# A change to a kernel

A Trainium2 kernel in raw Bass. Each change is traced through the code before it is run; then its result is given, and at the end why.

## The inputs

From the reference program:

~~~python
D_MODEL = 1024
BATCH = 1
SEQ = 256
DEPTH = 2
CHUNK = 64
N_MIXERS = 3
ROPE_THETA = 500000.0
EPS = 1e-6
NEG = -1e30
SWA_HEADS = 16
SWA_KV_HEADS = 2
SWA_HEAD_DIM = 64
SWA_WINDOW = 128
SWA_WINDOW_CHUNKS = SWA_WINDOW // CHUNK
SWA_ROT_DIM = SWA_HEAD_DIM // 4
SWA_QKV_DIM = (SWA_HEADS + 2 * SWA_KV_HEADS) * SWA_HEAD_DIM
SSM_D_INNER = 2 * D_MODEL
SSM_HEAD_DIM = 64
SSM_HEADS = SSM_D_INNER // SSM_HEAD_DIM
SSM_GROUPS = 8
SSM_STATE = 128
SSM_CONV = 4
SSM_BLOCK = CHUNK
SSM_CONV_DIM = SSM_D_INNER + 2 * SSM_GROUPS * SSM_STATE
SSM_IN_DIM = SSM_D_INNER + SSM_CONV_DIM + SSM_HEADS
MLA_HEADS = 16
MLA_Q_RANK = 768
MLA_KV_RANK = 256
MLA_NOPE_DIM = 64
MLA_ROPE_DIM = 32
MLA_V_DIM = 64
MLA_Q_BLOCK = 128
MLA_DOWN_DIM = MLA_Q_RANK + MLA_KV_RANK + MLA_ROPE_DIM
D_FF = 3584
N_EXPERTS = 8
TOP_K = 2
kernel_name = 'hybrid_swa_ssd_mla_moe_trunk'
~~~

The reference program's inputs, by name, type and shape:

~~~text
x: float32 [1, 256, 1024]
positions: int32 [1, 256]
ln_mix: float32 [2, 1024]
ln_ffn: float32 [2, 1024]
ln_final: float32 [1024]
swa_w_qkv: float32 [1, 1024, 1280]
swa_b_qkv: float32 [1, 1280]
swa_sinks: float32 [1, 16]
swa_w_o: float32 [1, 1024, 1024]
ssm_w_in: float32 [1, 1024, 6176]
ssm_conv_w: float32 [1, 4, 4096]
ssm_conv_b: float32 [1, 4096]
ssm_dt_bias: float32 [1, 32]
ssm_a_log: float32 [1, 32]
ssm_d: float32 [1, 32]
ssm_norm: float32 [1, 2048]
ssm_w_out: float32 [1, 2048, 1024]
mla_w_down: float32 [0, 1024, 1056]
mla_q_norm: float32 [0, 768]
mla_kv_norm: float32 [0, 256]
mla_w_uq: float32 [0, 768, 1536]
mla_w_ukv: float32 [0, 256, 2048]
mla_w_o: float32 [0, 1024, 1024]
ffn_w_gu: float32 [1, 1024, 7168]
ffn_w_down: float32 [1, 3584, 1024]
moe_w_router: float32 [1, 1024, 8]
moe_w_gu: float32 [1, 8, 1024, 7168]
moe_w_down: float32 [1, 8, 3584, 1024]
~~~

## The kernel

This version passes the check below. Parts that the changes do not touch are left out, as marked.

~~~python
import math
from contextlib import ExitStack
import numpy as np
import concourse.bass as bass
from concourse import mybir
ALU = mybir.AluOpType
ACT = mybir.ActivationFunctionType
F32 = mybir.dt.float32
F32R = mybir.dt.float32r
I32 = mybir.dt.int32
AXX = mybir.AxisListType.X
P = 128
T = 256
TT = T // P
D = 1024
KD = D // P
EPS = 1e-6
CH = 64
HEADS, KV, HD = 16, 2, 64
PAIRS = HEADS // 2
QKV = (HEADS + 2 * KV) * HD
# ... lines 22 to 26 left out
NJ = FF // 512
WIDE = [2] * (NJ // 2) + [NJ % 2]
FIRST = [8 * j for j in range(len(WIDE))]
ALIGN = 512
DI = 2 * D
KI = DI // P
G, REP, N = 8, 4, 128
SH = G * REP
CONV = 4
CT = (DI + 2 * G * N) // P
E = 8
# ... lines 38 to 43 stand in the diff
          ssm_w_in, ssm_conv_w, ssm_conv_b, ssm_dt_bias, ssm_a_log, ssm_d, ssm_norm, ssm_w_out,
          ffn_w_gu, ffn_w_down, moe_w_router, moe_w_gu, moe_w_down, out):
    ctx = ExitStack()
    def sb(name, shape, dt=F32):
        align = ALIGN if math.prod(shape[1:]) >= ALIGN // 4 else 32
        return ctx.enter_context(nc.sbuf_tensor(name, shape, dt, align_bytes=align))
    def sem(name):
        return ctx.enter_context(nc.semaphore(name))
    with ctx:
# ... lines 53 to 78 left out
        GR0, SO0, MOE0 = Z0 + 8, Z0 + 8 + 2 * G, Z0 + 8 + 2 * G + KI // 2
# ... lines 80 to 83 left out
        slot_loaded = [sem(f"slot_loaded{r}") for r in range(RING)]
        hi_ready = sem("hi_ready")
        lo_ready = sem("lo_ready")
        chunk_used = sem("chunk_used")
        def loads_until(n):
            return sum(16 * len(stream[m]) for m in range(n % RING, n + 1, RING))
        slot_base = [loads_until(MOE0 - RING + r) for r in range(RING)]
# ... lines 91 to 94 left out
        xs = sb("xs", [P, TT, D])
        hT = sb("hT", [P, KD, T])
        hT_hi = sb("hT_hi", [P, KD, T], F32R)
        hT_lo = sb("hT_lo", [P, KD, T], F32R)
        ident = sb("ident", [P, P])
        tri = sb("tri", [P, P])
        tri_lt = sb("tri_lt", [P, P])
        ones = sb("ones", [P, P])
        first_slot = sb("first_slot", [P, TT, E])
        jlt = sb("jlt", [P, E, E])
        invf = sb("invf", [P, NF])
        vT = sb("vT", [P, P])
# ... lines 107 to 110 left out
        alog = sb("alog", [P, SH])
        dsk = sb("dsk", [P, SH])
        dtw = sb("dtw", [P, KD, SH])
        rw = sb("rw", [P, KD, E])
# ... lines 115 to 120 stand in the diff
        acol = dts[:, 10:12].rearrange("p a b -> p (a b)")
        root_table = sb("root_table", [P, 5])
        zeros = sb("zeros", [P, 512])
        choice = sb("choice", [P, 2, TT, E])
        by_choice = sb("by_choice", [P, 2, TT, E])
# ... lines 126 to 132 stand in the diff
            with ExitStack() as held:
                return [held.enter_context(nc.sbuf_tensor(name, [P, *s[0]], s[1], align_bytes=ALIGN))[:]
                        for name, s in shapes.items()]
        qkv, kd, qT, kT, vmid, prob, pT, oT_hi = phase(
# ... lines 137 to 150 left out
        XC = xs[:].rearrange("p t (a b) -> p (t a b)", b=T).rearrange("p (s a b) -> p s a b", s=2, b=T)
        yT_hi, yT_lo = phase(yT_hi=((KI, T), F32R), yT_lo=((KI, T), F32R))
        sq_sums = rt[:, 10].rearrange("p (t g) -> p t g", t=TT)
        m_sg, m_hh, m_hT_hi, m_hT_lo, xgT_hi, xgT_lo, xg, yg, gain_row, cmp8 = phase(
# ... lines 155 to 161 stand in the diff
            gu, q = (c // 4 % 2, c % 4) if c < 24 else (c // 2 % 2, c % 2)
            return k * q, k, gu * FF + c // 8 * 1024, n
        def place_of(head):
            return (head % 2) * PAIRS + head // 2
        x_loaded, pos_loaded, vec_loaded, bc_loaded, bias_loaded, dtw_loaded = map(
            sem, ("x_loaded", "pos_loaded", "vec_loaded", "bc_loaded", "bias_loaded", "dtw_loaded"))
        const_ready, vec_T, vec_sb = map(sem, ("const_ready", "vec_T", "vec_sb"))
        sq_done, var_done, sqrt_done, xs_done, xT_mm, hT_done, h_done = map(
            sem, ("sq_done", "var_done", "sqrt_done", "xs_done", "xT_mm", "hT_done", "h_done"))
        angle_done, trig_done, qkv_mm, qkv_sb, rope_done, qkT_mm, qkT_sb, s_mm, sm_sub, sm_exp = map(
            sem, ("angle_done", "trig_done", "qkv_mm", "qkv_sb", "rope_done", "qkT_mm", "qkT_sb", "s_mm",
                  "sm_sub", "sm_exp"))
        p_ready, pT_mm, pT_sb, o_mm, o_sb, wo_mm = map(
            sem, ("p_ready", "pT_mm", "pT_sb", "o_mm", "o_sb", "wo_mm"))
        f_gate, f_up, f_silu, f_h, f_T, f_Tsb = map(
            sem, ("f_gate", "f_up", "f_silu", "f_h", "f_T", "f_Tsb"))
        c_dt, c_nabs, c_e, c_u1, c_ln, c_ea, c_dtA, c_acol, c_z, c_zs = map(
            sem, ("c_dt", "c_nabs", "c_e", "c_u1", "c_ln", "c_ea", "c_dtA", "c_acol", "c_z", "c_zs"))
        c_proj, c_u, c_pad, c_conv, c_xc, c_xT, c_cb, c_abc, c_xd, c_arg, c_exp, c_m, c_y, c_yadd = map(
            sem, ("c_proj", "c_u", "c_pad", "c_conv", "c_xc", "c_xT", "c_cb", "c_abc", "c_xd", "c_arg",
                  "c_exp", "c_m", "c_y", "c_yadd"))
        c_gated, c_sq, c_var, c_sqrt, c_yT, c_yTsb = map(
# ... lines 184 to 189 stand in the diff
            sem, ("m_silu", "m_h", "m_T", "m_This", "m_Tsb", "m_y", "m_ysb", "y_stored", "y_got_in"))
        y_free, zeros_ready, rows_cleared = map(sem, ("y_free", "zeros_ready", "rows_cleared"))
        out_ready, out_stored = map(sem, ("out_ready", "out_stored"))
        ffn_gain_loaded, gain_loaded = map(sem, ("ffn_gain_loaded", "gain_loaded"))
        hT_his, hT_los, o_los, f_This, c_yThi = map(sem, ("hT_his", "hT_los", "o_los", "f_This", "c_yThi"))
        block = ctx.enter_context(nc.Block())
        @block.sync
        def _(sp):
            for a, src in ((0, ln_mix), (16, ln_ffn), (32, ssm_norm), (48, ssm_conv_b)):
                rows = src.rearrange("l (k p) -> (l k) p", p=P)
                sp.dma_start(vecs[a:a + rows.shape[0], :], rows).then_inc(vec_loaded, 16)
# ... lines 201 to 213 left out
            def experts_chunks(at, e, a, b):
                for c in range(a, b):
                    sp.wait_ge(lo_ready, at * LAYER_CHUNKS + (MOE0 + c - RING + 1))
                    if c < 4 * NJ:
                        k0, k, a, n = gu_chunk(c)
                        src = block_of(moe_w_gu[0, e], k0, k, a, n)
                    else:
                        n = D
                        src = block_of(moe_w_down[0, e], 2 * (c - 4 * NJ), 2, 0, D)
                    dst = ring[:, c % RING, :].rearrange("p (k n) -> p k n", n=n)
# ... lines 224 to 239 stand in the diff
            pool_e.memset(zeros[:], 0.0).then_inc(zeros_ready, 1)
            pool_e.memset(tri[:], 1.0)
            pool_e.memset(tri_lt[:], 1.0)
            pool_e.memset(ones[:], 1.0)
# ... lines 244 to 246 left out
            pool_e.iota(first_slot[:], [[0, TT], [P, E]], base=0, channel_multiplier=0,
                        allow_small_or_imprecise_dtypes=True)
            pool_e.drain()
# ... lines 250 to 257 left out
            pool_e.drain()
            pool_e.memset(root_table[:], 0.0).then_inc(const_ready, 1)
            for dst, src in ((sinks_in, swa_sinks), (dtb, ssm_dt_bias), (alog, ssm_a_log), (dsk, ssm_d)):
                pool_e.dma_start(dst[:], src[0].partition_broadcast(P)).then_inc(bc_loaded, 16)
            pool_e.dma_start(rw[:], moe_w_router[0].rearrange("(k p) e -> p k e", p=P)).then_inc(bc_loaded, 16)
# ... lines 263 to 275 stand in the diff
                for i in range(2):
# ... lines 277 to 291 stand in the diff
        def _(act):
            act.dma_start(h[:], x[0].rearrange("(t p) d -> p t d", p=P)).then_inc(x_loaded, 16)
            def load_roots(q):
                act.activation(root_table[:, q:q + 1], ones[:, q:q + 1], ACT.Sqrt)
            def norm(q, ready, counts):
                load_roots(q)
                for t in range(TT):
                    act.wait_ge(ready, counts[t])
                    act.activation(xs[:, t, :], h[:, t, :], ACT.Square,
                                   accum_out=st[:, q, t:t + 1]).then_inc(sq_done, 1)
                act.wait_ge(var_done, q + 1)
                act.activation(st[:, q, 4:6], st[:, q, 2:4], ACT.Sqrt).then_inc(sqrt_done, 1)
# ... lines 304 to 313 left out
            def norm_hi(q):
                for i in range(4):
                    act.wait_ge(hT_done, 4 * q + i + 1)
                    part = (slice(None), slice((i % 2) * 4, (i % 2) * 4 + 4), slice((i // 2) * P, (i // 2 + 1) * P))
# ... lines 318 to 392 left out
            for s in range(G + 3):
# ... lines 394 to 426 left out
                if g >= 0:
                    act.wait_ge(c_yT, g + 1)
                    for t in range(TT):
                        act.activation(sq_out[:, t], y[:, g, t], ACT.Square,
                                       accum_out=sq_sums[:, t, g:g + 1]).then_inc(c_sq, 1)
                    for k in range(2):
                        act.activation(yT_hi[:, 2 * g + k], bank[7][:, k * T:(k + 1) * T], ACT.Copy,
                                       scale=vT[:, 32 + 2 * g + k:33 + 2 * g + k]).then_inc(c_yThi, 1)
# ... lines 435 to 437 left out
            act.dma_start(gain_row, ln_ffn[1].partition_broadcast(P)).then_inc(ffn_gain_loaded, 16)
            act.wait_ge(c_var, 1)
            act.activation(st[:, 4, 4:6], st[:, 4, 2:4], ACT.Sqrt).then_inc(c_sqrt, 1)
            def ahead_e(at, a, b):
                for c in range(a, b):
                    act.wait_ge(slot_loaded[c % RING], at * (LAYER_CHUNKS // RING * 16)
                                + (slot_base[c % RING] + 16 * (c // RING + 1)))
# ... lines 445 to 469 stand in the diff
                                   ACT.Copy).then_inc(m_This, 1)
                for j, wide in enumerate(WIDE):
                    up = FIRST[j] + 2 * wide
                    ahead_e(it, max(FIRST[j] + 3, AHEAD), up + 3)
                    for i in range(wide):
                        act.wait_ge(chunk_used, it * LAYER_CHUNKS + (MOE0 + up))
                        if j >= 1:
                            act.wait_ge(m_h, it * NJ + (2 * j - 2 + i + 1))
                        act.activation(m_sg[:, i], bank[i][:], ACT.Silu).then_inc(m_silu, 1)
                    ahead_e(it, up + 3, up + 4)
                    if j >= 1:
                        m_hi(2 * j - 2)
# ... lines 482 to 492 stand in the diff
                    if i == 0:
                        act.wait_ge(y_free, it + 1)
# ... lines 495 to 504 stand in the diff
        def _(pe):
            def product(o, stat, mov, start, stop):
# ... lines 507 to 509 left out
            def part(pair, *at):
# ... lines 511 to 518 left out
            def norm_T(q):
                for t in range(TT):
                    pe.wait_ge(xs_done, 2 * q + t + 1)
                    for k in range(KD):
                        ins = pe.transpose(bank[4 + 2 * t + k // 4][:, (k % 4) * P:(k % 4 + 1) * P],
                                           xs[:, t, k * P:(k + 1) * P], ident[:])
                        if k % 4 == 3:
                            ins.then_inc(xT_mm, 1)
# ... lines 527 to 619 left out
            def times_rows(n, stat, c, k_tiles, tiles=range(TT)):
                have(n + c)
                wv = chunk(n + c, D)
                for k in range(2):
                    for t in tiles:
                        for i in range(2):
                            ins = product(bank[2 * t + i][:], part(stat, 2 * c + k, slice(t * P, (t + 1) * P)),
                                          part(wv, k, slice(512 * i, 512 * (i + 1))), c == 0 and k == 0,
# ... lines 628 to 633 stand in the diff
                times_rows(FDN0, (f_hT_hi, f_hT_lo), c, KF)
            norm_T(2)
            pe.wait_ge(hT_done, 12)
# ... lines 637 to 651 left out
            pe.matmul(bank[7][:, 2 * SH:3 * SH], ones[:], dtA[:, 0, :], start=True, stop=True).then_inc(c_acol, 1)
            pe.wait_ge(c_zs, 8)
            def y_transposes(g):
# ... lines 655 to 657 left out
                for k in range(2):
                    for t in range(TT):
                        ins = pe.transpose(bank[7][:, k * T + t * P:k * T + (t + 1) * P],
                                           y[:, g, t, k * P:(k + 1) * P], ident[:])
# ... lines 662 to 668 stand in the diff
                        pe.wait_ge(c_u, 2 * s)
                    for half in range(2):
# ... lines 671 to 722 left out
                if s == G:
                    pe.wait_ge(c_xd, 2 * G)
                    for c in range(3):
                        out_product(c, (1,))
# ... lines 727 to 759 stand in the diff
                    pe.wait_ge(m_h, it * NJ + (f + 1))
                    if f >= 2:
                        pe.wait_ge(m_Tsb, it * NJ + (f - 1))
# ... lines 763 to 766 left out
                pe.wait_ge(xg_lo, it * 2 + 2)
                for j, wide in enumerate(WIDE):
                    chunks, k_tiles = 2 * wide, 4 // wide
                    for gu in range(2):
                        if j >= 1:
                            pe.wait_ge((m_silu, m_h)[gu], it * NJ + 2 * j)
                        for q in range(chunks):
# ... lines 774 to 776 left out
                            for i in range(wide):
                                for k in range(k_tiles):
                                    ins = product(bank[2 * gu + i][:], part((xgT_hi, xgT_lo), k_tiles * q + k),
                                                  part(wv, k, slice(512 * i, 512 * (i + 1))), q == 0 and k == 0,
                                                  q == chunks - 1 and k == k_tiles - 1)
                            ins.then_inc(chunk_used, 1)
                        if gu == 0 and j >= 1:
# ... lines 784 to 790 stand in the diff
                        m_transposes(NJ - 1)
                    have_e(4 * NJ + c)
                    wv = chunk(4 * NJ + c, D)
                    pe.wait_ge(m_Tsb, it * NJ + (c // 2 + 1))
                    for k in range(2):
                        for i in range(2):
                            ins = product(bank[6 + i][:], part((m_hT_hi, m_hT_lo), 2 * c + k),
                                          part(wv, k, slice(512 * i, 512 * (i + 1))), c == 0 and k == 0,
                                          c == 2 * NJ - 1 and k == 1)
# ... lines 800 to 810 stand in the diff
                dve.tensor_tensor(u, i, i, ALU.mult)
                dve.drain()
# ... lines 813 to 819 left out
            def norm(q, gain_at):
                dve.wait_ge(sq_done, 2 * q + 2)
                i = root(q, D, st[:, q], var_done, sqrt_done, 1, q + 1)
                for t in range(TT):
                    dve.tensor_scalar(xs[:, t, :], h[:, t, :], i[:, t:t + 1], None, ALU.mult).then_inc(xs_done, 1)
                for t in range(TT):
                    for k in (0, 4):
                        dve.wait_ge(xT_mm, 4 * q + 2 * t + k // 4 + 1)
                        dve.tensor_tensor(hT[:, k:k + 4, t * P:(t + 1) * P],
                                          bank[4 + 2 * t + k // 4][:].rearrange("p (a b) -> p a b", b=P),
                                          vT[:, gain_at + k:gain_at + k + 4].unsqueeze(2).to_broadcast([P, 4, P]),
                                          ALU.mult).then_inc(hT_done, 1)
                        if q < 3 and (t, k) != (0, 0):
                            norm_lo(q, 2 * t + k // 4 - 1)
                if q < 3:
                    norm_lo(q, 3)
            def norm_lo(q, i):
                dve.wait_ge(hT_his, 4 * q + i + 1)
                part = (slice(None), slice((i % 2) * 4, (i % 2) * 4 + 4), slice((i // 2) * P, (i // 2 + 1) * P))
# ... lines 839 to 869 left out
            for bits in (5, 13, 21, 60):
                part = float(np.float32(left)) if bits == 60 else math.floor(left * 2.0 ** bits) / 2.0 ** bits
# ... lines 872 to 874 left out
                src = trig[:, 2]
# ... lines 876 to 882 left out
            for t in range(TT):
# ... lines 884 to 897 left out
                src = qkv[(1 - t) * CH:(2 - t) * CH, t, (HEADS + KV) * HD:QKV]
                ins = dve.tensor_copy(vmid[(1 - t) * CH:(2 - t) * CH, :], src)
                ins.then_inc(rope_done, 1)
                dve.drain()
            scale = HD ** -0.5
# ... lines 903 to 908 stand in the diff
                for i in range(4):
                    dve.tensor_reduce(sm[:, t, 0, 4 * i:4 * i + 4],
                                      bank[4 * t + i][:].rearrange("p (a b) -> p a b", b=P), AXX, ALU.max)
# ... lines 912 to 932 left out
            for t in range(TT):
                for i in range(2):
                    dve.wait_ge(o_sb, 2 * t + i + 1)
                    part = (slice(None), slice(4 * i, 4 * i + 4), slice(t * P, (t + 1) * P))
# ... lines 937 to 1013 left out
            for s in range(G + 3):
# ... lines 1015 to 1068 left out
                if g >= 0:
                    dve.wait_ge(c_sq, 2 * (g + 1))
                    dve.wait_ge(c_yThi, 2 * g + 2)
                    for k in range(2):
                        dve.scalar_tensor_tensor(yT_lo[:, 2 * g + k], bank[7][:, k * T:(k + 1) * T],
                                                 vT[:, 32 + 2 * g + k:33 + 2 * g + k],
                                                 yT_hi[:, 2 * g + k].bitcast(F32), ALU.mult,
                                                 ALU.subtract).then_inc(c_yTsb, 1)
# ... lines 1077 to 1080 left out
            def ahead_e(at, a, b):
                for c in range(a, b):
                    dve.wait_ge(hi_ready, at * LAYER_CHUNKS + (MOE0 + c + 1))
# ... lines 1084 to 1105 stand in the diff
            dve.tensor_tensor(c[0], lj, le, ALU.is_gt)
            dve.tensor_tensor(c[1], lj, le, ALU.is_equal)
            dve.drain()
            dve.tensor_tensor(c[1], c[1], jlt[:].unsqueeze(1).to_broadcast([P, TT, E, E]), ALU.mult)
            dve.drain()
            dve.tensor_tensor(c[0], c[0], c[1], ALU.add)
            dve.drain()
# ... lines 1113 to 1161 stand in the diff
                                      bank[4 + f % 2][:].rearrange("p (a b) -> p a b", b=P),
                                      m_hT_hi[:, 4 * f:4 * f + 4, :].bitcast(F32), ALU.subtract).then_inc(m_Tsb, 1)
                def hidden(j):
                    for i in range(WIDE[j]):
                        f = 2 * j + i
                        dve.wait_ge(chunk_used, it * LAYER_CHUNKS + (MOE0 + FIRST[j] + 4 * WIDE[j]))
                        dve.wait_ge(m_silu, it * NJ + (f + 1))
                        if f >= 2:
                            dve.wait_ge(m_T, it * NJ + (f - 1))
                        dve.tensor_tensor(m_hh[:, i], m_sg[:, i], bank[2 + i][:], ALU.mult).then_inc(m_h, 1)
                for j, wide in enumerate(WIDE):
                    up = FIRST[j] + 2 * wide
                    if j >= 1:
                        hidden(j - 1)
                    ahead_e(it, FIRST[j] + 3, up + 3)
# ... lines 1177 to 1198 stand in the diff
            for t in range(TT):
                dve.scalar_tensor_tensor(xs[:, t], h[:, t], i[:, t:t + 1], gain_row, ALU.mult,
                                         ALU.mult).then_inc(out_ready, 1)
# ... lines 1202 to 1217 left out
~~~

## The check

Each version is built for the chip and then run in the instruction-level simulator with its race detector on. The run must end, and the outputs must be finite and agree with the reference within bounds. A version can fail by a data race, a semaphore race, a deadlock, NaN or inf, wrong values, a read of memory that it has not written, or a refusal by the build. The simulator fills memory that was never written with NaN and refuses most reads of bytes that still belong to an earlier tile.

## Change 1, to the kernel above

~~~diff
--- before.py
+++ after.py
@@ -38,6 +38,7 @@
 RING = 6
 SPLIT = 3
 AHEAD = 3
+FAR = 4096.0
 SLOT = 2048
 LAYER_CHUNKS = 6 * NJ
 def build(nc, x, positions, ln_mix, ln_ffn, ln_final, swa_w_qkv, swa_b_qkv, swa_sinks, swa_w_o,
@@ -115,6 +116,7 @@
         pos_i = sb("pos_i", [P, TT], I32)
         st = sb("st", [P, 5, 8])
         trig = sb("trig", [P, 4, TT, 2 * NF])
+        column = trig[:].rearrange("p a t f -> p (a t f)")
         sm = sb("sm", [P, TT, 4, HEADS])
         dts = sb("dts", [P, 12, 2 * SH])
         rt = sb("rt", [P, 16, TT * E])
@@ -126,7 +128,7 @@
         gates = sb("gates", [P, 2, TT])
         slots = sb("slots", [P, 2, TT])
         slots_i = sb("slots_i", [P, 2, TT], I32)
-        passes_i = sb("passes_i", [P, 1], I32)
+        last_i = sb("last_i", [P, 1], I32)
         xg_rows = nc.dram_tensor("xg_rows", (2 * E + 2, P, D), F32).ap()
         y_rows = nc.dram_tensor("y_rows", (2 * E, P, D), F32).ap()
         def phase(**shapes):
@@ -155,7 +157,9 @@
             m_sg=((2, 512), F32), m_hh=((2, 512), F32), m_hT_hi=((KF, P), F32R), m_hT_lo=((KF, P), F32R),
             xgT_hi=((KD, P), F32R), xgT_lo=((KD, P), F32R), xg=((D,), F32), yg=((D,), F32),
             gain_row=((D,), F32), cmp8=((2, TT, E * E), F32))
-        y_got, = phase(y_got=((2, TT, D), F32))
+        sel_first, logits_T = m_sg[:, 0, 0:T].rearrange("p (t s) -> p t s", t=TT), m_sg[0:E, 1, 0:T]
+        sel_last = cmp8[:].rearrange("p a t j -> p (a t j)").rearrange("p (t s) -> p t s", t=TT)
+        sel_last_T = zeros[:, 0:T].rearrange("p (t s) -> p t s", t=TT)
         bank = [ctx.enter_context(nc.psum_tensor(f"bank{i}", [P, 512], F32)) for i in range(8)]
         def gu_chunk(c):
             k, n = (2, 1024) if c < 24 else (4, 512)
@@ -184,6 +188,11 @@
             sem, ("c_gated", "c_sq", "c_var", "c_sqrt", "c_yT", "c_yTsb"))
         r_logit, r_max, r_exp, r_sel, r_cnt, r_passes, r_slots = map(
             sem, ("r_logit", "r_max", "r_exp", "r_sel", "r_cnt", "r_passes", "r_slots"))
+        rwg_ready, column_ready, so_first, raw_T, r_mm, r_sb, sel_ready, first_mm, first_hi = map(
+            sem, ("rwg_ready", "column_ready", "so_first", "raw_T", "r_mm", "r_sb", "sel_ready", "first_mm", "first_hi"))
+        last_ready, last_T, last_sb, y_left, y_right, back_mm, h_final, sq_final, y_added = map(
+            sem, ("last_ready", "last_T", "last_sb", "y_left", "y_right", "back_mm", "h_final", "sq_final",
+                  "y_added"))
         rows_ready, rows_sent, xg_loaded, xg_T, xg_hi, xg_lo = map(
             sem, ("rows_ready", "rows_sent", "xg_loaded", "xg_T", "xg_hi", "xg_lo"))
         m_silu, m_h, m_T, m_This, m_Tsb, m_y, m_ysb, y_stored, y_got_in = map(
@@ -224,16 +233,21 @@
                     sp.dma_start(dst, src).then_inc(slot_loaded[c % RING], 16)
             experts_chunks(0, 0, 0, RING)
             sp.wait_ge(r_passes, 1)
-            passes = sp.value_load(passes_i[0:1, 0:1], min_val=E, max_val=2 * E)
-            with sp.Fori(0, passes, E) as first:
+            last = sp.value_load(last_i[0:1, 0:1], min_val=E - 1, max_val=2 * E - 1)
+            with sp.Fori(0, last, E) as first:
                 with sp.Fori(0, E - 1) as e:
                     experts_chunks(first + e, e, RING, LAYER_CHUNKS)
                     experts_chunks(first + e + 1, e + 1, 0, RING)
                 experts_chunks(first + (E - 1), E - 1, RING, LAYER_CHUNKS)
                 experts_chunks(first + E, 0, 0, RING)
-            sp.wait_ge(out_ready, TT)
-            sp.dma_start(out[0].rearrange("(t p) d -> p t d", p=P), xs[:]).then_inc(out_stored, 16)
-            sp.wait_ge(out_stored, 16)
+            for r in range(RING):
+                sp.wait_ge(slot_loaded[r], last * (LAYER_CHUNKS // RING * 16)
+                           + (slot_base[r] + LAYER_CHUNKS // RING * 16 + 16))
+            sp.wait_ge(xg_loaded, last * 16 + 16)
+            for t in range(TT):
+                sp.wait_ge(out_ready, t + 1)
+                sp.dma_start(out[0, t * P:(t + 1) * P], xs[:, t]).then_inc(out_stored, 16)
+            sp.wait_ge(out_stored, 16 * TT)
         @block.gpsimd
         def _(pool_e):
             pool_e.memset(ident[:], 0.0)
@@ -263,13 +277,15 @@
             pool_e.dma_start(dtw[:], block_of(ssm_w_in[0], 0, KD, C0 + G * N, SH)).then_inc(dtw_loaded, 16)
             pool_e.wait_ge(zeros_ready, 1)
             pool_e.wait_ge(f_gate, 1)
+            pool_e.iota(column, [[1, P]], base=-int(FAR), channel_multiplier=0,
+                        allow_small_or_imprecise_dtypes=True).then_inc(column_ready, 1)
             for i in range(2 * E + 2):
                 for a in range(2):
                     pool_e.dma_start(xg_rows[i][:, 512 * a:512 * (a + 1)], zeros[:]).then_inc(rows_cleared, 16)
-            for i in range(E, 2 * E):
+            for i in range(E - 1, 2 * E):
                 for a in range(2):
                     pool_e.dma_start(y_rows[i][:, 512 * a:512 * (a + 1)], zeros[:]).then_inc(rows_cleared, 16)
-            pool_e.wait_ge(rows_cleared, 2 * (3 * E + 2) * 16)
+            pool_e.wait_ge(rows_cleared, 2 * (3 * E + 3) * 16)
             pool_e.wait_ge(rows_ready, TT)
             pool_e.wait_ge(r_slots, 1)
             for t in range(TT):
@@ -277,15 +293,19 @@
                     pool_e.indirect_dma_start(xg_rows.rearrange("i p d -> (i p) d"),
                                               bass.IndirectOffsetOnAxis(slots_i[:, i, t:t + 1], 0),
                                               xs[:, t], None).then_inc(rows_sent, 16)
+            pool_e.wait_ge(rows_sent, 16 * 2 * TT)
+            pool_e.dma_start(xg, xg_rows[1]).then_inc(xg_loaded, 16)
             pool_e.wait_ge(r_passes, 1)
-            passes = pool_e.value_load(passes_i[0:1, 0:1], min_val=E, max_val=2 * E)
+            last = pool_e.value_load(last_i[0:1, 0:1], min_val=E - 1, max_val=2 * E - 1)
             pool_e.sem_inc(y_free, 1)
-            with pool_e.Fori(0, passes) as it:
+            with pool_e.Fori(0, last) as it:
                 pool_e.wait_ge(y_stored, it * 16 + 16)
                 pool_e.sem_inc(y_free, 1)
-            for t in range(TT):
-                for i in range(2):
-                    pool_e.indirect_dma_start(y_got[:, i, t], None, y_rows.rearrange("i p d -> (i p) d"),
+            for i in range(2):
+                if i == 1:
+                    pool_e.wait_ge(y_added, TT)
+                for t in range(TT):
+                    pool_e.indirect_dma_start(xs[:, t], None, y_rows.rearrange("i p d -> (i p) d"),
                                               bass.IndirectOffsetOnAxis(slots_i[:, i, t:t + 1], 0)
                                               ).then_inc(y_got_in, 16)
         @block.scalar
@@ -445,25 +465,33 @@
                     act.wait_ge(chunk_used, at * LAYER_CHUNKS + (MOE0 + c - SPLIT + 1))
                     act.activation(w_hi[:, c % SPLIT], ring[:, c % RING], ACT.Copy).then_inc(hi_ready, 1)
             ahead_e(0, 0, 2)
-            norm(3, h_done, (10, 12))
+            load_roots(3)
+            for i in range(4):
+                act.wait_ge(xT_mm, 12 + i + 1)
+                part = (slice(None), slice((i % 2) * 4, (i % 2) * 4 + 4), slice((i // 2) * P, (i // 2 + 1) * P))
+                act.activation(hT[part], bank[4 + i][:].rearrange("p (a b) -> p a b", b=P), ACT.Copy).then_inc(raw_T, 1)
+            act.wait_ge(var_done, 4)
+            act.activation(st[:, 3, 4:6], st[:, 3, 2:4], ACT.Sqrt).then_inc(sqrt_done, 1)
+            act.wait_ge(r_mm, 1)
+            act.activation(logits_T, bank[0][0:E, 0:T], ACT.Copy).then_inc(r_sb, 1)
+            for k in range(KD):
+                act.wait_ge(first_mm, k + 1)
+                act.activation(xgT_hi[:, k], bank[2 + k // 4][:, (k % 4) * P:(k % 4 + 1) * P], ACT.Copy,
+                               scale=vT[:, 24 + k:25 + k]).then_inc(first_hi, 1)
+            ahead_e(0, 2, AHEAD)
             act.wait_ge(r_max, 1)
             act.activation(rt[:, 2], rt[:, 1], ACT.Exp).then_inc(r_exp, 1)
             act.wait_ge(rows_ready, TT)
             act.dma_start(gain_row, ln_final.partition_broadcast(P)).then_inc(gain_loaded, 16)
-            ahead_e(0, 2, AHEAD)
             act.wait_ge(r_passes, 1)
-            passes = act.value_load(passes_i[0:1, 0:1], min_val=E, max_val=2 * E)
-            def rows_split(at):
+            last = act.value_load(last_i[0:1, 0:1], min_val=E - 1, max_val=2 * E - 1)
+            def rows_split(it):
                 for i in range(2):
-                    act.wait_ge(xg_T, at * 2 + (i + 1))
+                    act.wait_ge(xg_T, it * 2 + (i + 1))
                     act.activation(xgT_hi[:, 4 * i:4 * i + 4], bank[i][:].rearrange("p (a b) -> p a b", b=P),
                                    ACT.Copy).then_inc(xg_hi, 1)
-            act.wait_ge(rows_sent, 16 * 2 * TT)
-            act.dma_start(xg, xg_rows[0]).then_inc(xg_loaded, 16)
-            rows_split(0)
-            act.dma_start(xg, xg_rows[1]).then_inc(xg_loaded, 16)
             act.sem_inc(m_ysb, 2)
-            with act.Fori(0, passes) as it:
+            def expert(it, is_last):
                 def m_hi(f):
                     act.wait_ge(m_T, it * NJ + (f + 1))
                     act.activation(m_hT_hi[:, 4 * f:4 * f + 4, :], bank[4 + f % 2][:].rearrange("p (a b) -> p a b", b=P),
@@ -482,11 +510,23 @@
                         m_hi(2 * j - 1)
                     ahead_e(it, up + 4, up + 2 * wide + 3)
                 c = 4 * NJ + 3
-                rows_split(it + 1)
+                if is_last:
+                    act.wait_ge(last_T, 1)
+                    act.activation(sel_last_T, bank[0][:, 0:T].rearrange("p (t s) -> p t s", t=TT), ACT.Copy
+                                   ).then_inc(last_sb, 1)
+                else:
+                    rows_split(it)
                 ahead_e(it, c, c + 4)
                 m_hi(NJ - 1)
-                act.dma_start(xg, xg_rows[it + 2]).then_inc(xg_loaded, 16)
+                if not is_last:
+                    act.dma_start(xg, xg_rows[it + 2]).then_inc(xg_loaded, 16)
                 ahead_e(it, c + 4, LAYER_CHUNKS)
+                if is_last:
+                    load_roots(4)
+                    act.wait_ge(m_y, it + 1)
+                    act.wait_ge(y_free, it + 1)
+                    act.activation(yg[:, 0:512], bank[6][:], ACT.Copy).then_inc(y_left, 1)
+                    return
                 ahead_e(it + 1, 0, AHEAD)
                 for i in range(2):
                     act.wait_ge(*((m_y, it + 1), (chunk_used, it * LAYER_CHUNKS + (MOE0 + LAYER_CHUNKS)))[i])
@@ -495,10 +535,14 @@
                     act.activation(yg[:, 512 * i:512 * (i + 1)], bank[6 + i][:], ACT.Copy).then_inc(m_ysb, 1)
                 act.wait_ge(m_ysb, it * 2 + 4)
                 act.dma_start(y_rows[it], yg).then_inc(y_stored, 16)
-            for r in range(AHEAD, RING):
-                act.wait_ge(slot_loaded[r], passes * (LAYER_CHUNKS // RING * 16) + (slot_base[r] + 16))
-            act.wait_ge(xg_loaded, passes * 16 + 32)
-            load_roots(4)
+            with act.Fori(0, last) as it:
+                expert(it, False)
+            expert(last, True)
+            for n in range(2):
+                for t in range(TT):
+                    act.wait_ge(h_final, 2 * n + t + 1)
+                    act.activation(xs[:, t, 512 * n:512 * (n + 1)], h[:, t, 512 * n:512 * (n + 1)], ACT.Square,
+                                   accum_out=rt[:, 12, 2 * n + t:2 * n + t + 1]).then_inc(sq_final, 1)
             act.wait_ge(var_done, 5)
             act.activation(st[:, 4, 4:6], st[:, 4, 2:4], ACT.Sqrt).then_inc(sqrt_done, 1)
         @block.tensor
@@ -628,6 +672,7 @@
                                           c == k_tiles // 2 - 1 and k == 1)
                 if tiles[-1] == TT - 1:
                     ins.then_inc(chunk_used, 1)
+                return ins
             for c in range(KF // 2):
                 if c % 2 == 0:
                     pe.wait_ge(f_Tsb, 2 * (c // 2 + 1))
@@ -662,7 +707,7 @@
                 ins.then_inc(c_yT, 1)
             def out_product(c, tiles=range(TT)):
                 pe.wait_ge(c_yTsb, 2 * c + 2)
-                times_rows(SO0, (yT_hi, yT_lo), c, KI, tiles)
+                return times_rows(SO0, (yT_hi, yT_lo), c, KI, tiles)
             for s in range(G + 2):
                 if s < G:
                     if s >= 1:
@@ -727,33 +772,53 @@
             for c in (3, 4):
                 out_product(c)
             y_transposes(G - 1)
-            for c in (5, 6, 7):
+            for c in (5, 6):
                 out_product(c)
-            norm_T(3)
-            pe.wait_ge(hT_done, 16)
-            pe.wait_ge(bc_loaded, 5 * 16)
+            out_product(7, (0,)).then_inc(so_first, 1)
+            out_product(7, (1,))
             for t in range(TT):
                 for k in range(KD):
-                    ins = pe.matmul(bank[0][:, t * E:(t + 1) * E], hT[:, k, t * P:(t + 1) * P], rw[:, k, :],
+                    if k % 4 == 0:
+                        pe.wait_ge(h_done, 8 + 2 * t + k // 4 + 1)
+                    ins = pe.transpose(bank[4 + 2 * t + k // 4][:, (k % 4) * P:(k % 4 + 1) * P],
+                                       h[:, t, k * P:(k + 1) * P], ident[:])
+                    if k % 4 == 3:
+                        ins.then_inc(xT_mm, 1)
+            pe.wait_ge(rwg_ready, 1)
+            for t in range(TT):
+                for k in range(KD):
+                    if k % 4 == 0:
+                        pe.wait_ge(raw_T, 2 * t + k // 4 + 1)
+                    ins = pe.matmul(bank[0][0:E, t * P:(t + 1) * P], rw[:, k, :], hT[:, k, t * P:(t + 1) * P],
                                     start=(k == 0), stop=(k == KD - 1))
+            ins.then_inc(r_mm, 1)
+            pe.wait_ge(r_sb, 1)
+            for t in range(TT):
+                ins = pe.transpose(bank[0][:, T + t * E:T + (t + 1) * E], logits_T[:, t * P:(t + 1) * P],
+                                   ident[0:E, 0:E])
             ins.then_inc(r_logit, 1)
             pe.wait_ge(r_sel, 1)
             chosen = rt[:, 5].rearrange("p (t e) -> p t e", t=TT)
             pe.matmul(bank[1][:, 0:E], tri_lt[:], chosen[:, 0, :], start=True, stop=True)
             pe.matmul(bank[1][:, E:2 * E], ones[:], chosen[:, 0, :], start=True, stop=False)
-            pe.matmul(bank[1][:, E:2 * E], tri_lt[:], chosen[:, 1, :], start=False, stop=True)
+            pe.matmul(bank[1][:, E:2 * E], tri_lt[:], chosen[:, 1, :], start=False, stop=True).then_inc(r_cnt, 1)
             pe.matmul(bank[1][:, 2 * E:3 * E], ones[:], chosen[:, 0, :], start=True, stop=False)
             pe.matmul(bank[1][:, 2 * E:3 * E], ones[:], chosen[:, 1, :], start=False, stop=True).then_inc(r_cnt, 1)
+            pe.wait_ge(sel_ready, 1)
+            for k in range(KD):
+                for t in range(TT):
+                    ins = pe.matmul(bank[2 + k // 4][:, (k % 4) * P:(k % 4 + 1) * P], h[:, t, k * P:(k + 1) * P],
+                                    sel_first[:, t], start=(t == 0), stop=(t == TT - 1))
+                ins.then_inc(first_mm, 1)
             pe.wait_ge(r_passes, 1)
-            passes = pe.value_load(passes_i[0:1, 0:1], min_val=E, max_val=2 * E)
-            def rows_transposed(at):
-                pe.wait_ge(xg_loaded, at * 16 + 16)
+            last = pe.value_load(last_i[0:1, 0:1], min_val=E - 1, max_val=2 * E - 1)
+            def rows_transposed(it):
+                pe.wait_ge(xg_loaded, it * 16 + 16)
                 for k in range(KD):
                     ins = pe.transpose(bank[k // 4][:, (k % 4) * P:(k % 4 + 1) * P], xg[:, k * P:(k + 1) * P], ident[:])
                     if k % 4 == 3:
                         ins.then_inc(xg_T, 1)
-            rows_transposed(0)
-            with pe.Fori(0, passes) as it:
+            def expert(it, is_last):
                 def have_e(c):
                     pe.wait_ge(lo_ready, it * LAYER_CHUNKS + (MOE0 + c + 1))
                 def m_transposes(f):
@@ -784,7 +849,13 @@
                             m_transposes(2 * j - 2)
                             m_transposes(2 * j - 1)
                 pe.wait_ge(m_silu, it * NJ + NJ)
-                rows_transposed(it + 1)
+                if is_last:
+                    pe.wait_ge(last_ready, 1)
+                    for t in range(TT):
+                        ins = pe.transpose(bank[0][:, t * P:(t + 1) * P], sel_last[:, t], ident[:])
+                    ins.then_inc(last_T, 1)
+                else:
+                    rows_transposed(it)
                 pe.wait_ge(m_ysb, it * 2 + 2)
                 for c in range(2 * NJ):
                     if c == 4:
@@ -800,11 +871,24 @@
                             if c == 2 * NJ - 1 and k == 1 and i == 0:
                                 ins.then_inc(m_y, 1)
                     ins.then_inc(chunk_used, 1)
+            with pe.Fori(0, last) as it:
+                expert(it, False)
+            expert(last, True)
+            pe.wait_ge(last_sb, 1)
+            for n in range(2):
+                pe.wait_ge((y_left, y_right)[n], 1)
+                for t in range(TT):
+                    pe.matmul(bank[2 * n + t][:], sel_last_T[:, t], yg[:, 512 * n:512 * (n + 1)], start=True,
+                              stop=True).then_inc(back_mm, 1)
         @block.vector
         def _(dve):
+            def variance(n, src, var):
+                dve.tensor_scalar(src[:, 2:4], src[:, 0:2], 1.0 / n, EPS, ALU.mult, ALU.add).then_inc(var, 1)
             def root(q, n, src, var, rooted, v_inc, rooted_at):
-                s, v, r, i, u = (src[:, 2 * a:2 * a + 2] for a in (0, 1, 2, 3, 0))
-                dve.tensor_scalar(v, s, 1.0 / n, EPS, ALU.mult, ALU.add).then_inc(var, v_inc)
+                variance(n, src, var)
+                return inverse(src, rooted, rooted_at)
+            def inverse(src, rooted, rooted_at):
+                v, r, i, u = (src[:, 2 * a:2 * a + 2] for a in (1, 2, 3, 0))
                 dve.wait_ge(rooted, rooted_at)
                 dve.reciprocal(i, r)
                 dve.drain()
@@ -903,6 +987,8 @@
             dve.wait_ge(bc_loaded, 5 * 16)
             dve.tensor_copy(sinks[:].rearrange("p (b a) -> p b a", b=2),
                             sinks_in[:].rearrange("p (a b) -> p b a", b=2))
+            dve.tensor_tensor(rw[:], rw[:], vT[:, 24:32].unsqueeze(2).to_broadcast([P, KD, E]),
+                              ALU.mult).then_inc(rwg_ready, 1)
             dve.drain()
             for t in range(TT):
                 dve.wait_ge(s_mm, t + 1)
@@ -1084,22 +1170,23 @@
                     dve.tensor_tensor(w_lo[:, c % SPLIT], ring[:, c % RING], w_hi[:, c % SPLIT].bitcast(F32),
                                       ALU.subtract).then_inc(lo_ready, 1)
             ahead_e(0, 0, 2)
-            dve.wait_ge(chunk_used, SO0 + KI // 2)
-            for t in range(TT):
+            for t in range(TT):
+                dve.wait_ge(*((so_first, 1), (chunk_used, SO0 + KI // 2))[t])
                 for n in range(2):
                     hh = h[:, t, 512 * n:512 * (n + 1)]
                     dve.scalar_tensor_tensor(hh, bank[2 * t + n][:], i[:, t:t + 1], hh, ALU.mult,
                                              ALU.add).then_inc(h_done, 1)
-            norm(3, 24)
-            dve.wait_ge(ffn_gain_loaded, 16)
-            for t in range(TT):
-                dve.tensor_tensor(xs[:, t], xs[:, t], gain_row, ALU.mult).then_inc(rows_ready, 1)
+            dve.drain()
+            for t in range(TT):
+                dve.scalar_tensor_tensor(xs[:, t], h[:, t], 1.0, h[:, t], ALU.mult, ALU.mult,
+                                         accum_out=st[:, 3, t:t + 1])
+            dve.drain()
+            variance(D, st[:, 3], var_done)
             r2 = [rt[:, i] for i in range(16)]
             r3 = [rt[:, i].rearrange("p (t e) -> p t e", t=TT) for i in range(16)]
             dve.wait_ge(r_logit, 1)
-            dve.tensor_copy(r2[0], bank[0][:, 0:TT * E])
-            dve.drain()
-            dve.tensor_reduce(rt[:, 7, 0:TT], r3[0], AXX, ALU.max)
+            dve.tensor_copy(r2[0], bank[0][:, T:T + TT * E])
+            dve.drain()
             c = [cmp8[:, i].rearrange("p t (e j) -> p t e j", e=E) for i in range(2)]
             lj = r3[0].unsqueeze(2).to_broadcast([P, TT, E, E])
             le = r3[0].unsqueeze(3).to_broadcast([P, TT, E, E])
@@ -1113,49 +1200,79 @@
             dve.tensor_reduce(r3[3], c[0], AXX, ALU.add)
             dve.drain()
             dve.tensor_scalar(r2[5], r2[3], 1.5, None, ALU.is_lt).then_inc(r_sel, 1)
+            inv = inverse(st[:, 3], sqrt_done, 4)
+            dve.tensor_reduce(rt[:, 7, 0:TT], r3[0], AXX, ALU.max)
+            place = bank[1][:, 0:2 * E].rearrange("p (t e) -> p t e", t=TT)
+            dve.wait_ge(column_ready, 1)
+            dve.wait_ge(r_cnt, 1)
+            dve.scalar_tensor_tensor(rt[:, 11, 0:TT], r3[5][:, :, 0], -FAR, place[:, :, 0], ALU.mult, ALU.add)
+            dve.drain()
+            for t in range(TT):
+                ins = dve.tensor_scalar(sel_first[:, t], column, rt[:, 11, t:t + 1], inv[:, t:t + 1], ALU.is_equal,
+                                        ALU.mult)
+            ins.then_inc(sel_ready, 1)
+            dve.wait_ge(r_cnt, 2)
+            dve.tensor_reduce(rt[:, 9, 0:1], bank[1][:, 2 * E:3 * E], AXX, ALU.max)
+            dve.tensor_scalar(r3[6], place, P - 0.5, float((E - 1) * P), ALU.is_gt, ALU.mult)
+            dve.drain()
+            dve.tensor_scalar(rt[:, 9, 1:2], rt[:, 9, 0:1], P + 0.5, float(E), ALU.is_gt, ALU.mult)
+            dve.tensor_tensor(r3[6], r3[6], first_slot[:], ALU.add)
+            dve.drain()
+            dve.tensor_scalar(last_i[:], rt[:, 9, 1:2], float(E - 1), None, ALU.add).then_inc(r_passes, 1)
+            dve.tensor_tensor(r3[6], r3[6], place, ALU.add)
+            for k in range(KD):
+                dve.wait_ge(first_hi, k + 1)
+                ins = dve.scalar_tensor_tensor(xgT_lo[:, k], bank[2 + k // 4][:, (k % 4) * P:(k % 4 + 1) * P],
+                                               vT[:, 24 + k:25 + k], xgT_hi[:, k].bitcast(F32), ALU.mult, ALU.subtract)
+                if k % 4 == 3:
+                    ins.then_inc(xg_lo, 1)
+            ahead_e(0, 2, AHEAD)
+            dve.tensor_tensor(r3[1], r3[0], rt[:, 7, 0:TT].unsqueeze(2).to_broadcast([P, TT, E]), ALU.subtract)
             for i in range(2):
                 dve.tensor_scalar(choice[:, i], r3[3], float(i), None, ALU.is_equal)
-            dve.tensor_tensor(r3[1], r3[0], rt[:, 7, 0:TT].unsqueeze(2).to_broadcast([P, TT, E]),
-                              ALU.subtract).then_inc(r_max, 1)
-            dve.drain()
-            dve.wait_ge(r_exp, 1)
-            dve.tensor_tensor(r2[4], r2[2], r2[5], ALU.mult)
-            dve.drain()
-            dve.tensor_reduce(rt[:, 8, 0:TT], r3[4], AXX, ALU.add)
-            dve.drain()
-            dve.reciprocal(rt[:, 8, 0:TT], rt[:, 8, 0:TT])
-            dve.drain()
-            dve.tensor_tensor(by_choice[:], choice[:], r3[4].unsqueeze(1).to_broadcast([P, 2, TT, E]), ALU.mult)
-            dve.drain()
-            dve.tensor_reduce(gates[:], by_choice[:], AXX, ALU.add)
-            dve.drain()
-            dve.tensor_tensor(gates[:], gates[:], rt[:, 8, 0:TT].unsqueeze(1).to_broadcast([P, 2, TT]), ALU.mult)
-            dve.wait_ge(r_cnt, 1)
-            place = bank[1][:, 0:2 * E].rearrange("p (t e) -> p t e", t=TT)
-            dve.tensor_reduce(rt[:, 9, 0:1], bank[1][:, 2 * E:3 * E], AXX, ALU.max)
-            dve.tensor_scalar(r3[6], place, P - 0.5, float((E - 1) * P), ALU.is_gt, ALU.mult)
-            dve.drain()
-            dve.tensor_scalar(rt[:, 9, 1:2], rt[:, 9, 0:1], P + 0.5, float(E), ALU.is_gt, ALU.mult)
-            dve.tensor_tensor(r3[6], r3[6], first_slot[:], ALU.add)
-            dve.drain()
-            dve.tensor_scalar(passes_i[:], rt[:, 9, 1:2], float(E), None, ALU.add).then_inc(r_passes, 1)
-            dve.tensor_tensor(r3[6], r3[6], place, ALU.add)
-            dve.drain()
+            dve.drain()
+            dve.tensor_tensor(r3[1], r3[1], inv.unsqueeze(2).to_broadcast([P, TT, E]), ALU.mult).then_inc(r_max, 1)
             dve.tensor_tensor(by_choice[:], choice[:], r3[6].unsqueeze(1).to_broadcast([P, 2, TT, E]), ALU.mult)
             dve.drain()
             dve.tensor_reduce(slots[:], by_choice[:], AXX, ALU.add)
             dve.drain()
             dve.tensor_copy(slots_i[:], slots[:]).then_inc(r_slots, 1)
-            ahead_e(0, 2, AHEAD)
+            dve.wait_ge(ffn_gain_loaded, 16)
+            for t in range(TT):
+                dve.scalar_tensor_tensor(xs[:, t], h[:, t], inv[:, t:t + 1], gain_row, ALU.mult,
+                                         ALU.mult).then_inc(rows_ready, 1)
             dve.wait_ge(r_passes, 1)
-            passes = dve.value_load(passes_i[0:1, 0:1], min_val=E, max_val=2 * E)
-            def rows_split(at):
+            last = dve.value_load(last_i[0:1, 0:1], min_val=E - 1, max_val=2 * E - 1)
+            def shares():
+                dve.wait_ge(r_exp, 1)
+                dve.tensor_tensor(r2[4], r2[2], r2[5], ALU.mult)
+                dve.drain()
+                dve.tensor_reduce(rt[:, 8, 0:TT], r3[4], AXX, ALU.add)
+                dve.drain()
+                dve.reciprocal(rt[:, 8, 0:TT], rt[:, 8, 0:TT])
+                dve.tensor_tensor(by_choice[:], choice[:], r3[4].unsqueeze(1).to_broadcast([P, 2, TT, E]), ALU.mult)
+                dve.drain()
+                dve.tensor_reduce(gates[:], by_choice[:], AXX, ALU.add)
+                dve.tensor_tensor(rt[:, 13, 0:TT], r3[4][:, :, E - 1], rt[:, 8, 0:TT], ALU.mult)
+                dve.tensor_scalar(rt[:, 9, 2:3], rt[:, 9, 1:2], float(P), (E - 1) * P + FAR, ALU.mult, ALU.add)
+                dve.drain()
+                dve.tensor_tensor(gates[:], gates[:], rt[:, 8, 0:TT].unsqueeze(1).to_broadcast([P, 2, TT]), ALU.mult)
+                dve.tensor_scalar(rt[:, 14, 0:TT], r3[6][:, :, E - 1], rt[:, 9, 2:3], None, ALU.subtract)
+                dve.drain()
+                for t in range(TT):
+                    ins = dve.tensor_scalar(sel_last[:, t], column, rt[:, 14, t:t + 1], rt[:, 13, t:t + 1],
+                                            ALU.is_equal, ALU.mult)
+                ins.then_inc(last_ready, 1)
+            def rows_added(i, t):
+                dve.wait_ge(y_got_in, 16 * TT * (i + 1))
+                dve.scalar_tensor_tensor(h[:, t], xs[:, t], gates[:, i, t:t + 1], h[:, t], ALU.mult,
+                                         ALU.add).then_inc(y_added, 1)
+            def rows_split(it):
                 for i in range(2):
-                    dve.wait_ge(xg_hi, at * 2 + (i + 1))
+                    dve.wait_ge(xg_hi, it * 2 + (i + 1))
                     dve.tensor_tensor(xgT_lo[:, 4 * i:4 * i + 4], bank[i][:].rearrange("p (a b) -> p a b", b=P),
                                       xgT_hi[:, 4 * i:4 * i + 4].bitcast(F32), ALU.subtract).then_inc(xg_lo, 1)
-            rows_split(0)
-            with dve.Fori(0, passes) as it:
+            def expert(it, is_last):
                 def m_lo(f):
                     dve.wait_ge(m_This, it * NJ + (f + 1))
                     dve.tensor_tensor(m_hT_lo[:, 4 * f:4 * f + 4, :],
@@ -1177,22 +1294,41 @@
                     if j >= 1:
                         m_lo(2 * j - 2)
                         m_lo(2 * j - 1)
-                    ahead_e(it, up + 3, up + 2 * wide + 3)
+                    if is_last and j == 0:
+                        shares()
+                    if is_last and j == 2:
+                        rows_added(0, 0)
+                    ahead_e(it, up + 3, up + wide + 3)
+                    if is_last and j == 2:
+                        rows_added(0, 1)
+                    ahead_e(it, up + wide + 3, up + 2 * wide + 3)
                 c = 4 * NJ + 3
                 hidden(len(WIDE) - 1)
-                rows_split(it + 1)
+                if not is_last:
+                    rows_split(it)
                 ahead_e(it, c, c + 4)
                 m_lo(NJ - 1)
-                ahead_e(it, c + 4, LAYER_CHUNKS)
-                ahead_e(it + 1, 0, AHEAD)
-            for i in range(2):
+                ahead_e(it, c + 4, c + 6)
+                if is_last:
+                    rows_added(1, 0)
+                ahead_e(it, c + 6, c + 8)
+                if is_last:
+                    rows_added(1, 1)
+                ahead_e(it, c + 8, LAYER_CHUNKS)
+                if not is_last:
+                    ahead_e(it + 1, 0, AHEAD)
+            with dve.Fori(0, last) as it:
+                expert(it, False)
+            expert(last, True)
+            dve.wait_ge(chunk_used, last * LAYER_CHUNKS + (MOE0 + LAYER_CHUNKS))
+            dve.tensor_copy(yg[:, 512:1024], bank[7][:]).then_inc(y_right, 1)
+            for n in range(2):
                 for t in range(TT):
-                    dve.wait_ge(y_got_in, 16 * 2 * TT)
-                    dve.scalar_tensor_tensor(h[:, t], y_got[:, i, t], gates[:, i, t:t + 1], h[:, t], ALU.mult, ALU.add)
-                dve.drain()
-            for t in range(TT):
-                dve.scalar_tensor_tensor(xs[:, t], h[:, t], 1.0, h[:, t], ALU.mult, ALU.mult,
-                                         accum_out=st[:, 4, t:t + 1])
+                    dve.wait_ge(back_mm, 2 * n + t + 1)
+                    hh = h[:, t, 512 * n:512 * (n + 1)]
+                    dve.tensor_tensor(hh, hh, bank[2 * n + t][:], ALU.add).then_inc(h_final, 1)
+            dve.wait_ge(sq_final, 4)
+            dve.tensor_tensor(st[:, 4, 0:2], rt[:, 12, 0:2], rt[:, 12, 2:4], ALU.add)
             dve.drain()
             i = root(4, D, st[:, 4], var_done, sqrt_done, 1, 5)
             dve.wait_ge(gain_loaded, 16)
~~~

### Trace

1. Hunks in order.
 - Names: FAR=4096; `column` is trig viewed as 4*2*16=128 columns; passes_i becomes last_i; y_got is dropped; sel_first and logits_T sit in m_sg, sel_last in cmp8, sel_last_T in zeros; new semaphores.
 - sync: loops bounded by last, tail waits moved here, output stored per t.
 - gpsimd: iota into column, one more cleared y_rows block, load of xg_rows[1], two-stage gather into xs.
 - scalar: hT copies from banks 4-7, logits copy from bank 0, xgT_hi from banks 2-3, expert() peeled.
 - tensor: so_first, raw h transposes, logits in bank 0, counts in bank 1 with two r_cnt increments, first_mm in banks 2-3, return products in banks 0-3.
 - vector: variance/inverse split, scaled rw, sel_first, shares, rows_added, final sum.

2. so_first. `out_product(7, (0,))` has tiles[-1]=0, so `chunk_used` is not incremented and the returned ins is the last product, into bank 1. DVE reads banks 0-1 while PE writes banks 2-3. Then `chunk_used, SO0 + KI // 2` covers t=1. Transposes wait h_done 9, 10, 11, 12, against 8 from the earlier layers plus 4. The logits in bank 0 start only after 12, so DVE has finished with that bank.

3. rw is multiplied by vT[:,24:32], which is ln_ffn layer 1 (rows 24-31), and rwg_ready orders it. The product is [E,128] per t, copied by ACT after r_mm and transposed back to columns 256-271 after r_sb. The missing 1/rms is positive, so the ranking is unchanged; r3[1] is multiplied by inv before Exp. This closes.

4. Is column safe? trig's 128 floats belong to rope; the iota follows f_gate, which comes after attention. sel_first compares with place-4096 for chosen tokens: place 0 meets column 0, place 127 meets column 127, place 128 meets none. Unchosen tokens give a value of at least 0, never equal. For last=7, sel_last subtracts 7*128+4096; for last=15, 15*128+4096, and a spilled slot is 14*128+place with place 128..255. Unchosen tokens carry weight 0.

5. Clears: 18*2 + 9*2 = 54, and the wait is 2*(27)*16 = 54*16. y_rows[last] stays zero for the gather, and its share comes from the back product. When last=15, block 7 is overwritten only after y_free, which follows the clears.

6. Expert loop. it=0 uses xgT from first_mm; xg_lo is 2 from the k=3 and k=7 increments. rows_transposed(0) waits xg_loaded 16 from Pool, and ACT loads xg_rows[2] after xg_T 2. A middle trip, it=3: xg_loaded 64, xg_lo wait 8; supplied 2+2*3=8. Loads total 1+last, as sync waits. The last trip performs no load and waits m_ysb last*2+2, supplied by the initial 2 and 2 per trip.

7. y_free reaches 1+last, and ACT waits last+1. DVE writes `yg[:, 512:1024]` with no y_free wait; is the earlier store still reading yg? rows_added waited on y_got_in, which Pool issues only after its last y_stored wait. That chain closes it. The second gather into xs waits y_added 2, so the first rows were consumed. The ring tail equals the old formula with passes=last+1.

8. Deadlock check: ACT passes r_sb, waits first_mm 1..8, then splits chunk 2, then r_max. DVE reaches sel_ready from r_cnt 1 and sqrt_done 4, then first_hi 1..8, then chunk 2, then r_max. PE does r_cnt, sel_ready, first_mm, r_passes. No cycle appears.

9. Bank 1. PE now issues
`pe.matmul(bank[1][:, E:2 * E], tri_lt[:], chosen[:, 1, :], start=False, stop=True).then_inc(r_cnt, 1)` and immediately two more matmuls into `bank[1][:, 2 * E:3 * E]`. DVE does `dve.wait_ge(r_cnt, 1)` and reads `place[:, :, 0]`, columns 0 and 8 of bank 1, on all 128 partitions. Does anything hold PE's third group back until that read ends? The next PE wait is `sel_ready`, after both matmuls. Does anything hold DVE until they finish? Its `r_cnt, 2` wait comes after the read. The columns are disjoint, 0-15 against 16-23, so no byte overlaps, but the Trainium skill's PSUM page says a TensorE write and a VectorE read in one bank and quadrant collide at disjoint columns too, and software must order them. The removed form had one increment after the fifth matmul, which did order it. The pair is unordered.

10. Banks 2 and 3. `ins.then_inc(first_mm, 1)` fires after each k. For k=0 ACT reads columns 0-127 of bank 2 while PE writes columns 128-255 for k=1; the same holds at k=1 and 2, and at 4-6 in bank 3. `first_hi` k+1 then lets DVE read block k while ACT reads block k+1 of that bank. PE has no wait between k steps. At k=3 the next write moves to bank 3. Several further same-bank pairs are therefore unordered, ACT against DVE among them.

11. Final products: banks 0-3 are free by then (last_sb, m_silu, m_h). h_final orders ACT squares; rt row 12 pairs columns 0,1 with 2,3, matching t. These close.

12. Weighing. Values, counts and deadlock all close. What remains is bank sharing: bank 1 after r_cnt 1 is met first, then banks 2-3 under first_mm. No wait separates either pair, and the bytes never overlap, so the result depends on bank-level ordering being enforced, which the check's stated PSUM conflict covers. The forecast is a PSUM bank conflict, first at DVE's read of `place` beside PE's third count group.

Verdict before the run: it fails with a data race (chance of passing: 36 in 100).

### Result

The version failed with a data race.

~~~text
PsumBankConflict: PSUM bank conflict (core 0): DVE READ(bank1) and the earlier PE WRITE(bank1) both use PSUM bank 1, partitions 0-31, and nothing orders them: the earlier instruction is PE instruction #3054 and engine DVE is only synchronized with PE instructions through #3052.
Prior Instruction I-5618 :  PE Matmult out=[dt.float32@bank1_set+16:[[512, 128], [1, 8]]] in=[dt.float32@rt_set+88:[[256, 128], [1, 8]], dt.float32@ones_set:[[128, 128], [1, 128]]] start_tensor_calc=False stop_tensor_calc=True tile_size=(128, 128) tile_position=(0, 0)  update:S[r_cnt]++1
Current Instruction I-8034 : DVE TensorScalarPtr wait:S[r_cnt]>=1 out=[dt.float32@rt_set+176:[[256, 128], [1, 2]]] in=[dt.float32@rt_set+80:[[256, 128], [8, 2]], -4096, dt.float32@bank1_set:[[512, 128], [8, 2]]] op0=AluOpType.mult reverse0=False op1=AluOpType.add reverse1=False apply_transpose=False is_tensor_scalar_addr=False is_scalar_tensor_tensor=True is_tensor_tensor_scan=False negate_second_output=False 
~~~

## Trying a fix

Step 9 found it: DVE's `r_cnt, 1` read of `place` meets PE #3054, the third count group at bank 1 column 16, while DVE is synchronized only through #3052. Bank 0 is free for that group. Step 10's pairs in banks 2 and 3 need handing over bank by bank.

~~~diff
--- before.py
+++ after.py
@@ -476,5 +476,5 @@
             act.activation(logits_T, bank[0][0:E, 0:T], ACT.Copy).then_inc(r_sb, 1)
             for k in range(KD):
-                act.wait_ge(first_mm, k + 1)
+                act.wait_ge(first_mm, k // 4 + 1)
                 act.activation(xgT_hi[:, k], bank[2 + k // 4][:, (k % 4) * P:(k % 4 + 1) * P], ACT.Copy,
                                scale=vT[:, 24 + k:25 + k]).then_inc(first_hi, 1)
@@ -803,6 +803,6 @@
             pe.matmul(bank[1][:, E:2 * E], ones[:], chosen[:, 0, :], start=True, stop=False)
             pe.matmul(bank[1][:, E:2 * E], tri_lt[:], chosen[:, 1, :], start=False, stop=True).then_inc(r_cnt, 1)
-            pe.matmul(bank[1][:, 2 * E:3 * E], ones[:], chosen[:, 0, :], start=True, stop=False)
-            pe.matmul(bank[1][:, 2 * E:3 * E], ones[:], chosen[:, 1, :], start=False, stop=True).then_inc(r_cnt, 1)
+            pe.matmul(bank[0][:, 2 * E:3 * E], ones[:], chosen[:, 0, :], start=True, stop=False)
+            pe.matmul(bank[0][:, 2 * E:3 * E], ones[:], chosen[:, 1, :], start=False, stop=True).then_inc(r_cnt, 1)
             pe.wait_ge(sel_ready, 1)
             for k in range(KD):
@@ -810,5 +810,6 @@
                     ins = pe.matmul(bank[2 + k // 4][:, (k % 4) * P:(k % 4 + 1) * P], h[:, t, k * P:(k + 1) * P],
                                     sel_first[:, t], start=(t == 0), stop=(t == TT - 1))
-                ins.then_inc(first_mm, 1)
+                if k % 4 == 3:
+                    ins.then_inc(first_mm, 1)
             pe.wait_ge(r_passes, 1)
             last = pe.value_load(last_i[0:1, 0:1], min_val=E - 1, max_val=2 * E - 1)
@@ -1213,5 +1214,5 @@
             ins.then_inc(sel_ready, 1)
             dve.wait_ge(r_cnt, 2)
-            dve.tensor_reduce(rt[:, 9, 0:1], bank[1][:, 2 * E:3 * E], AXX, ALU.max)
+            dve.tensor_reduce(rt[:, 9, 0:1], bank[0][:, 2 * E:3 * E], AXX, ALU.max)
             dve.tensor_scalar(r3[6], place, P - 0.5, float((E - 1) * P), ALU.is_gt, ALU.mult)
             dve.drain()
@@ -1222,5 +1223,5 @@
             dve.tensor_tensor(r3[6], r3[6], place, ALU.add)
             for k in range(KD):
-                dve.wait_ge(first_hi, k + 1)
+                dve.wait_ge(first_hi, 4 * (k // 4) + 4)
                 ins = dve.scalar_tensor_tensor(xgT_lo[:, k], bank[2 + k // 4][:, (k % 4) * P:(k % 4 + 1) * P],
                                                vT[:, 24 + k:25 + k], xgT_hi[:, k].bitcast(F32), ALU.mult, ALU.subtract)
~~~

`r_sel` follows DVE's logits read, so bank 0 is free, and `r_passes` follows its count read. `first_mm` now totals 2; DVE waits for `first_hi` 4 or 8, after ACT has left that bank. No wait forms a cycle and no space is added. The remaining risk is a fault the early stop hid, in the peeled last expert or an alias resting on left-out lines. Chance of passing: 77 in 100.

The patched version stopped with an error in the simulator.

~~~text
RuntimeError: Attempt to update semaphore #204 xg_loaded but it's being used by a software dma
~~~

### A second try, on top of the first

The run shows no bank conflict now; the first fault is gone and one behind it shows. The message names `xg_loaded`, semaphore #204, updated while a software DMA uses it. The change moved the first load, `pool_e.dma_start(xg, xg_rows[1])`, from ACT to Pool, whose DMAs are software-generated, but kept its `.then_inc(xg_loaded, 16)`. ACT's hardware DMA of `xg_rows[it + 2]` adds to the same semaphore. A repair can give each kind its own. Keeping the load on Pool spares ACT a wait for `rows_sent`. With `xg_first` on that load, ACT has supplied `it * 16` on `xg_loaded` before trip `it`, and `last * 16` in all, so PE and sync wait for those and for `xg_first` 16. No other printed semaphore mixes Pool DMAs with SP or ACT ones.

~~~diff
--- before.py
+++ after.py
@@ -194,6 +194,6 @@
             sem, ("last_ready", "last_T", "last_sb", "y_left", "y_right", "back_mm", "h_final", "sq_final",
                   "y_added"))
-        rows_ready, rows_sent, xg_loaded, xg_T, xg_hi, xg_lo = map(
-            sem, ("rows_ready", "rows_sent", "xg_loaded", "xg_T", "xg_hi", "xg_lo"))
+        rows_ready, rows_sent, xg_first, xg_loaded, xg_T, xg_hi, xg_lo = map(
+            sem, ("rows_ready", "rows_sent", "xg_first", "xg_loaded", "xg_T", "xg_hi", "xg_lo"))
         m_silu, m_h, m_T, m_This, m_Tsb, m_y, m_ysb, y_stored, y_got_in = map(
             sem, ("m_silu", "m_h", "m_T", "m_This", "m_Tsb", "m_y", "m_ysb", "y_stored", "y_got_in"))
@@ -244,5 +244,6 @@
                 sp.wait_ge(slot_loaded[r], last * (LAYER_CHUNKS // RING * 16)
                            + (slot_base[r] + LAYER_CHUNKS // RING * 16 + 16))
-            sp.wait_ge(xg_loaded, last * 16 + 16)
+            sp.wait_ge(xg_first, 16)
+            sp.wait_ge(xg_loaded, last * 16)
             for t in range(TT):
                 sp.wait_ge(out_ready, t + 1)
@@ -295,5 +296,5 @@
                                               xs[:, t], None).then_inc(rows_sent, 16)
             pool_e.wait_ge(rows_sent, 16 * 2 * TT)
-            pool_e.dma_start(xg, xg_rows[1]).then_inc(xg_loaded, 16)
+            pool_e.dma_start(xg, xg_rows[1]).then_inc(xg_first, 16)
             pool_e.wait_ge(r_passes, 1)
             last = pool_e.value_load(last_i[0:1, 0:1], min_val=E - 1, max_val=2 * E - 1)
@@ -815,5 +816,6 @@
             last = pe.value_load(last_i[0:1, 0:1], min_val=E - 1, max_val=2 * E - 1)
             def rows_transposed(it):
-                pe.wait_ge(xg_loaded, it * 16 + 16)
+                pe.wait_ge(xg_first, 16)
+                pe.wait_ge(xg_loaded, it * 16)
                 for k in range(KD):
                     ins = pe.transpose(bank[k // 4][:, (k % 4) * P:(k % 4 + 1) * P], xg[:, k * P:(k + 1) * P], ident[:])
~~~

Pool alone raises `xg_first` and ACT alone `xg_loaded`. Trip 0 waits for 16 and 0, trip 3 for 16 and 48, which trips 0 to 2 supplied. ACT's load still follows PE's transposes through `xg_T`, so no uncounted increment races. One semaphore is added, and the wait for 0 holds at once. What is left is a fault later in the expert loop or in the final products, which neither run has shown to be sound. Chance of passing: 79 in 100.

The patched version passed the check.

The pass confirms the patch as a whole: it ends the refusal over `xg_loaded`, and the bank hunks leave no conflict reported. It cures both faults; it was not run on a chip. It gives up ACT's and DVE's block-by-block start within banks 2 and 3. No run tested those hunks alone. "moved the first load" is loose: before the change, `xg_rows[1]` was ACT's second load, after `xg_rows[0]`.

## Why change 1 failed

The Trainium skill's page "PSUM — Partial Sum Buffer" gives the first rule: two engines in one bank and quadrant must be ordered, even at different columns. Before the change, a single `r_cnt` increment after the fifth matmul released DVE, and so protected these lines.

The second rule comes from the simulator's refusal: while a software DMA uses a semaphore, another kind of update to it is an error, however well the counts add up. Before the change, ACT issued every load that raised `xg_loaded`. The Trainium skill's page "DMA: Bandwidth & Descriptors" says that DMAs issued from GpSimd use software descriptor generation and those from ACT hardware generation, and advises a dedicated semaphore for DMA.

A chip could be harmed by the first fault (not run): the PSUM page measured a TensorE write against a VectorE read, with the collision error and wrong read data. It happens only if the accesses overlap in time.

The trace in hindsight. Step 9 decided the first run: its write, wait value and read match the message. Step 12 is wrong in one clause: it speaks of "the check's stated PSUM conflict", but the check's text names data races and no PSUM conflict. Step 1's 128 columns rest on `NF`, whose line is left out; the iota's `[[1, P]]` agrees. Step 10's pairs are real by the code, but no message named them. The patched version raises `first_mm` once per full bank, and DVE waits for `first_hi` 4 or 8, so each bank passes from PE to ACT to DVE.

Step 6 added Pool's and ACT's increments of `xg_loaded` correctly, but did not ask whether both kinds of DMA may raise one semaphore. The second run refused exactly that, so step 12's view that only bank sharing remained was too narrow. The first result settles its doubt about disjoint bytes.

To carry over. When a semaphore increment is moved earlier within a run of matmuls, list every later PE write into the same PSUM bank and quadrant and check that the released reader is ordered against each, whatever columns they touch. When a DMA is moved to another engine, check also which kind of DMA already raises its semaphore.
